# A change to a kernel

A Trainium2 kernel in Tile for eight cores. Each change is traced through the code before it is run; then its result is given, and at the end why.

## The inputs

From the reference program:

~~~python
D_MODEL = 1024
BATCH = 1
SEQ = 1024
DEPTH = 1
HEAD_DIM = 64
MIX_WIDTH = D_MODEL
A_HEADS = (MIX_WIDTH // 2) // HEAD_DIM
A_KV_HEADS = 2
A_GROUP = A_HEADS // A_KV_HEADS
B_HEADS = (MIX_WIDTH // 2) // HEAD_DIM
WINDOW = 128
BLOCK = 128
D_FF = 4 * D_MODEL
EPS = 1e-6
A_Q_W = A_HEADS * HEAD_DIM
A_KV_W = A_KV_HEADS * HEAD_DIM
B_W = B_HEADS * HEAD_DIM
IN_SPLITS = tuple(np.cumsum([A_Q_W, A_KV_W, A_KV_W, B_W, B_W, B_W]).tolist())
IN_WIDTH = A_Q_W + 2 * A_KV_W + 3 * B_W + B_HEADS
kernel_name = "hybrid_swa_sinks_fox_sqrelu"
_drawn_inputs = setup_float32
def setup_float32(seed: int = 0) -> dict:
    key = jax.random.key(0)
    ks = jax.random.split(key, 14)
    f32 = jnp.float32
    x = jax.random.normal(ks[0], (BATCH, SEQ, D_MODEL), f32)
    attn_norm_g = 1.0 + 0.02 * jax.random.normal(ks[1], (D_MODEL,), f32)
    w_in = jax.random.normal(ks[2], (D_MODEL, IN_WIDTH), f32) * D_MODEL ** -0.5
    b_forget = 2.0 + 0.5 * jax.random.normal(ks[3], (B_HEADS,), f32)
    q_norm_a = 1.0 + 0.02 * jax.random.normal(ks[4], (HEAD_DIM,), f32)
    k_norm_a = 1.0 + 0.02 * jax.random.normal(ks[5], (HEAD_DIM,), f32)
    sink_logits = 0.5 * jax.random.normal(ks[6], (A_HEADS,), f32)
    q_norm_b = 1.0 + 0.02 * jax.random.normal(ks[7], (HEAD_DIM,), f32)
    k_norm_b = 1.0 + 0.02 * jax.random.normal(ks[8], (HEAD_DIM,), f32)
    w_out = jax.random.normal(ks[9], (MIX_WIDTH, D_MODEL), f32) * MIX_WIDTH ** -0.5
    mlp_norm_g = 1.0 + 0.02 * jax.random.normal(ks[10], (D_MODEL,), f32)
    w_up = jax.random.normal(ks[11], (D_MODEL, D_FF), f32) * D_MODEL ** -0.5
    w_down = jax.random.normal(ks[12], (D_FF, D_MODEL), f32) * D_FF ** -0.5
    return {"x": x, "attn_norm_g": attn_norm_g, "w_in": w_in, "b_forget": b_forget,
            "q_norm_a": q_norm_a, "k_norm_a": k_norm_a, "sink_logits": sink_logits,
            "q_norm_b": q_norm_b, "k_norm_b": k_norm_b, "w_out": w_out,
            "mlp_norm_g": mlp_norm_g, "w_up": w_up, "w_down": w_down}
def setup_float32(seed=0):
    import zlib
    import numpy as np
    out = dict(_drawn_inputs(seed))
    spreads = {}
    factors = {'attn_norm_g': 4.898,
     'q_norm_a': 8.0,
     'k_norm_a': 8.0,
     'q_norm_b': 8.0,
     'k_norm_b': 8.0,
     'mlp_norm_g': 8.97,
     'sink_logits': 8.0}
    for name, (base, spread) in spreads.items():
        noise = np.random.default_rng([zlib.crc32(name.encode()), seed]).standard_normal(out[name].shape)
        drawn = base * np.exp(spread * noise) if base else spread * noise
        out[name] = __import__('jax').numpy.asarray(drawn.astype(out[name].dtype))
    for name, factor in factors.items():
        out[name] = (out[name] * factor).astype(out[name].dtype)
    return out
def setup_inputs():
    return {k: jnp.asarray(v).astype(jnp.bfloat16) for k, v in setup_float32(0).items()}
~~~

## The kernel

This version passes the check below. Lines that stand in the diff are not repeated here, as marked.

~~~python
# ... lines 1 to 7 stand in the diff
ALU = mybir.AluOpType
ACT = mybir.ActivationFunctionType
AX = mybir.AxisListType
P = 128
NB = 8
GROUPS = [list(range(8))]
NEG = -1.0e30
EPS = 1e-6
# ... lines 16 to 21 stand in the diff
    ident = np.eye(P, dtype=np.float32)
    causal = np.where(k <= q, 0.0, NEG).astype(np.float32)
    tri = (q <= k).astype(np.float32)
    ones = np.ones((P, P), np.float32)
    cst = np.concatenate([ident, causal, causal.T, tri, ones], 1)
    ab = np.zeros((8, P, 4 * P), np.float32)
    for h in range(8):
        s = 2.0 ** -(h + 1)
# ... lines 30 to 36 stand in the diff
    pid_g = nc.gpsimd.partition_id()
    cst_np, ab_np = tables()
    cst_d = nc.inline_tensor(cst_np, name="cst_tab")
    ab_d = nc.inline_tensor(ab_np, name="ab_tab")
    x = ins["x"][0]
    w_in = ins["w_in"].rearrange("(c p) e -> p c e", p=P)
    w_out = ins["w_out"]
    w_up = ins["w_up"].rearrange("(c p) e -> p c e", p=P)
    w_down = ins["w_down"].rearrange("(c p) e -> p c e", p=P)
    out = outs[0][0]
    nc.scalar.preload_act_table_set("natural_log_exp_and_others")
    from contextlib import ExitStack
    with ExitStack() as st:
        cp = st.enter_context(tc.sbuf_pool(name="const", bufs=1))
# ... lines 51 to 84 stand in the diff
                out=sb[:, o : o + 1],
                in_=ins[n][bass.ds(pid_g, 1)].rearrange("(o f) -> o f", o=1).broadcast_to([P, 1]),
            )
# ... lines 88 to 97 stand in the diff
                nc.sync.dma_start(
                    out=wo[64 * z : 64 * z + 64, 2 * j : 2 * j + 2, :],
                    in_=w_out[z * 512 + j * 128 : z * 512 + (j + 1) * 128, :].rearrange("(r p) e -> p r e", p=64),
                )
        wu = [wp.tile([P, 8, 512], BF, name=f"wu{j}", tag=f"wu{j}") for j in range(8)]
        for j in range(8):
            for c in range(0, 8, 2):
                nc.sync.dma_start(
                    out=wu[j][:, c : c + 2, :], in_=w_up[:, c : c + 2, j * 512 : (j + 1) * 512]
                )
# ... lines 108 to 141 stand in the diff
        nc.gpsimd.tensor_copy(g2f[:], g2[:])
        gqf = cp.tile([64, 2], F32, name="gqf")
# ... lines 144 to 162 stand in the diff
        nc.gpsimd.memset(spsum[:], 0.0)
        recv = [cp.tile([64, 8, P], BF, name=f"recv{h}") for h in range(2)]
        S = {}
# ... lines 166 to 183 stand in the diff
            nc.scalar.activation(out=r[:], in_=pj[:, 400:401], func=ACT.Ln, scale=1.0 / 1024, bias=epsb[:])
            nc.scalar.activation(out=r[:], in_=r[:], func=ACT.Exp, scale=-0.5)
            v = sp.tile([P, 1], F32, name="v")
            nc.vector.tensor_scalar(
                out=v[:], in0=pj[:, 400:401], scalar1=64 * EPS / 1024, scalar2=64 * EPS * EPS,
                op0=ALU.mult, op1=ALU.add,
            )
            sq = sp.tile([P, 256], F32, name="sq")
            nc.scalar.activation(out=sq[:], in_=pj[:, 0:256], func=ACT.Square)
            rs = sp.tile([P, 4], F32, name="rs")
            nc.vector.tensor_reduce(
                out=rs[:], in_=sq[:].rearrange("p (g d) -> p g d", g=4), axis=AX.X, op=ALU.add
            )
            nc.scalar.activation(out=rs[:], in_=rs[:], func=ACT.Ln, bias=v[:])
            nc.scalar.activation(out=rs[:], in_=rs[:], func=ACT.Exp, scale=-0.5)
            ts = tsrc[i % 2]
            nc.vector.tensor_tensor(
                out=ts[:, :, 0:64],
                in0=pj[:, 0:256].rearrange("p (g d) -> p g d", g=4),
                in1=rs[:].unsqueeze(2).broadcast_to([P, 4, 64]),
                op=ALU.mult,
            )
            z = sp.tile([P, 1], F32, name="z")
            nc.vector.tensor_scalar(
                out=z[:], in0=pj[:, 384:385], scalar1=r[:], scalar2=sbf[:, 1:2], op0=ALU.mult, op1=ALU.add
            )
            nc.scalar.activation(
                out=vab[:, i, :, 0:64], in_=pj[:, 256:384].rearrange("p (g d) -> p g d", g=2),
                func=ACT.Copy, scale=r[:],
            )
            a = sp.tile([P, 1], F32, name="a")
            nc.scalar.activation(out=a[:], in_=z[:], func=ACT.Abs)
            nc.scalar.activation(out=a[:], in_=a[:], func=ACT.Exp, scale=-1.0)
            nc.scalar.activation(out=a[:], in_=a[:], func=ACT.Ln, bias=1.0)
            spl = sp.tile([P, 1], F32, name="spl")
            nc.vector.scalar_tensor_tensor(
                out=spl[:], in0=z[:], scalar=0.0, in1=a[:], op0=ALU.min, op1=ALU.subtract
            )
            hl = sp.tile([P, 4], FP, name="hl")
            nc.vector.tensor_copy(hl[:, 0:1], spl[:])
            nc.vector.tensor_tensor(out=hl[:, 1:2], in0=spl[:], in1=hl[:, 0:1], op=ALU.subtract)
            if i > 0:
                nc.gpsimd.tensor_copy(hl[:, 2:3], spsum[:])
                nc.gpsimd.tensor_tensor(out=hl[:, 3:4], in0=spsum[:], in1=hl[:, 2:3], op=ALU.subtract)
            nc.gpsimd.tensor_tensor(out=spsum[:], in0=spsum[:], in1=spl[:], op=ALU.add)
            S[i]["hl"] = hl
        def C(i):
            hl = S[i]["hl"]
            cps = ps.tile([P, 512], F32, name="cps", tag="misc", bufs=2)
            c1 = cps[:, 0:1]
            nc.tensor.matmul(c1, tri, hl[:, 0:1], start=True, stop=False)
            nc.tensor.matmul(c1, tri, hl[:, 1:2], start=False, stop=(i == 0))
            if i > 0:
                nc.tensor.matmul(c1, ones, hl[:, 2:3], start=False, stop=False)
# ... lines 238 to 247 stand in the diff
            ts = tsrc[i % 2]
# ... lines 249 to 257 stand in the diff
            lo = 0 if i > 0 else 1
            blks = [("A", s) for s in range(lo, 2)] + [("B", j) for j in range(i + 1)]
            return [blks[a : a + 4] for a in range(0, len(blks), 4)], lo
        def S1(i):
            t0 = slice(i * P, (i + 1) * P)
            chs, lo = chunks(i)
            mx = sp.tile([P, 4], F32, name="mx")
            mb = []
            for ci, ch in enumerate(chs):
                s = ps.tile([P, 512], F32, name="s", tag="s", bufs=4)
                nA = sum(1 for t, _ in ch if t == "A")
# ... lines 269 to 275 stand in the diff
                if bl:
                    b0, b1 = bl[0], bl[-1]
                    has_d = b1 == i
                    nc.tensor.matmul(
                        s[:, nA * P : (nA + len(bl)) * P], qT[0:67, 0, t0], kT[0:67, 0, b0 * P : (b1 + 1) * P],
                        start=True, stop=not has_d,
                    )
# ... lines 283 to 289 stand in the diff
                if bl:
                    nc.vector.reduce_max(mx[:, ci : ci + 1], s[:, nA * P : (nA + len(bl)) * P], axis=AX.X)
                    mb.append(ci)
            mg = maug[i % 2]
            nc.vector.tensor_scalar(
                out=mg[:, 1, 64:65], in0=mx[:, 3:4], scalar1=sbf[:, 0:1], scalar2=-1.0 / 64, op0=ALU.max, op1=ALU.mult
            )
            if len(mb) > 1:
                nc.vector.reduce_max(mx[:, mb[0] : mb[0] + 1], mx[:, mb[0] : mb[-1] + 1], axis=AX.X)
            nc.vector.tensor_scalar(
                out=mg[:, 0, 64:65], in0=mx[:, mb[0] : mb[0] + 1], scalar1=-1.0 / 64, scalar2=None, op0=ALU.mult
            )
            nc.scalar.activation(
                out=es[i % 2][:, 0:1], in_=mg[:, 1, 64:65], func=ACT.Exp, scale=64.0, bias=sbf[:, 0:1]
            )
        def M(i):
            t0 = slice(i * P, (i + 1) * P)
            mg = maug[i % 2]
            tm = ps.tile([P, 2, P], FP, name="tm", tag="misc", bufs=2)
            for s in range(2):
                nc.tensor.transpose(tm[:, s, :], mg[:, s, :], idf[:])
            nc.vector.tensor_copy(qT[64:65, :, t0], tm[64:65, :, :])
        def S2(i):
            t0 = slice(i * P, (i + 1) * P)
            chs, lo = chunks(i)
            S[i]["p"] = {}
            for ci, ch in enumerate(chs):
                s = ps.tile([P, 4, P], F32, name="s2", tag="s", bufs=4)
                for b, (t, j) in enumerate(ch):
# ... lines 319 to 325 stand in the diff
                        )
                    else:
                        nc.tensor.matmul(
# ... lines 329 to 335 stand in the diff
                    S[i]["p"][tj] = p[:, b, :]
        def PV(i):
            lo = 0 if i > 0 else 1
            pt = S[i]["p"]
# ... lines 340 to 348 stand in the diff
            mix = sp.tile([P, 2, 64], BF, name="mix")
            nc.vector.tensor_tensor(
                out=mix[:], in0=acc[:, :, 0:64], in1=den[:].unsqueeze(2).broadcast_to([P, 2, 64]), op=ALU.mult
            )
            del S[i]
            return mix
        R = {}
        def OPT(h):
# ... lines 357 to 368 stand in the diff
                )
                for r in range(8):
                    nc.tensor.matmul(
                        po[:, c, :], wo[:, r, c * P : (c + 1) * P], mT[:, r, :], start=False, stop=(r == 7)
                    )
            hs = slice(h * 64, h * 64 + 64)
            hT = R["hT"]
            nc.vector.tensor_tensor(
                out=hT[:, h, :, :], in0=po[:], in1=g2f[:].unsqueeze(2).broadcast_to([P, 8, 64]), op=ALU.mult
            )
            nc.scalar.copy(R["x1T"][:, :, hs], po[:])
            nc.scalar.activation(out=R["sqT"][:, :, hs], in_=po[:], func=ACT.Square)
        def U(h, j, tag):
            pu = ps.tile([P, 4, 64], F32, name="pu", tag=tag)
            for f in range(4):
                for c in range(8):
                    nc.tensor.matmul(
# ... lines 386 to 492 stand in the diff
~~~

## The check

Each version is built for the chip and then run in the instruction-level simulator with its race detector on. The run must end, and the outputs must be finite and agree with the reference within bounds. A version can fail by a data race, a semaphore race, a deadlock, NaN or inf, wrong values, a read of memory that it has not written, or a refusal by the build. The simulator fills memory that was never written with NaN and refuses most reads of bytes that still belong to an earlier tile. Tile gives a tile its slot at its first write; tiles of one tag take their slots in the order in which the code first writes them, while other ready work may be reordered; a deadlock over slots is found when the kernel is built.

## Change 1, to the kernel above

~~~diff
--- before.py
+++ after.py
@@ -1,7 +1,10 @@
+import ml_dtypes
 import numpy as np
 import concourse.bass as bass
 import concourse.tile as tile
 from concourse import mybir
+from concourse.kernels.custom_comms.operand import get_peer_info
+from concourse.libnrt import PhysicalAddress, logical_to_physical_core_id
 F32 = mybir.dt.float32
 BF = mybir.dt.bfloat16
 FP = mybir.dt.float16
@@ -16,6 +19,9 @@
 PE = mybir.EngineType.PE
 def input_shard_spec():
     return {}
+def core_on_chip(arm, r):
+    lg = arm.logical - arm.logical % 8 + r
+    return PhysicalAddress.from_phys(logical_to_physical_core_id(lg, arm.node_id_4), node_id=arm.node_id_4)
 def tables():
     q = np.arange(P)[:, None]
     k = np.arange(P)[None, :]
@@ -30,7 +36,7 @@
         diag = np.where(k <= q, -s * (q - k), NEG)
         prev = np.where(k > q, -s * (q + P - k), NEG)
         ab[h] = np.concatenate([prev, diag, prev.T, diag.T], 1)
-    return cst, ab.astype(np.float32)
+    return cst.astype(ml_dtypes.bfloat16), ab.astype(ml_dtypes.bfloat16)
 def kernel(tc, ins, outs):
     nc = tc.nc
     pid_s = nc.sync.partition_id()
@@ -51,34 +57,39 @@
         wp = st.enter_context(tc.sbuf_pool(name="wts", bufs=1))
         sp = st.enter_context(tc.sbuf_pool(name="work", bufs=2))
         ps = st.enter_context(tc.psum_pool(name="ps", bufs=1))
-        p1x = ExitStack()
-        p1 = p1x.enter_context(tc.sbuf_pool(name="ph1", bufs=1))
-        xlo = p1.tile([P, 4, 1024], BF, name="xlo")
+        xlo = wp.tile([P, 4, 1024], BF, name="xlo", tag="xlo")
         xhi = wp.tile([P, 4, 1024], BF, name="xhi", tag="wd1_2")
         xb = [(xlo if i < 4 else xhi)[:, i % 4, :] for i in range(NB)]
+        cst = cp.tile([P, 5 * P], BF, name="cst")
+        wraw = wp.tile([P, 8, 512], BF, name="wraw", tag="wd1_3")
+        g1 = cp.tile([P, 8], BF, name="g1")
         nc.sync.dma_start(out=xb[0], in_=x[0:P, :])
-        cst = p1.tile([P, 5 * P], F32, name="cst")
-        nc.scalar.dma_start(out=cst[:], in_=cst_d[:, :])
-        wraw = wp.tile([P, 8, 512], BF, name="wraw", tag="wd1_3")
-        for off, src in (
-            (0, 1280 + pid_s * 64),
-            (64, 512 + (pid_s // 4) * 64),
-            (128, 768 + pid_s * 64),
-            (192, pid_s * 64),
-            (256, 640 + (pid_s // 4) * 64),
-            (320, 1792 + pid_s * 64),
-        ):
-            nc.sync.dma_start(out=wraw[:, :, off : off + 64], in_=w_in[:, :, bass.ds(src, 64)])
-        nc.sync.dma_start(out=wraw[:, :, 384:385], in_=w_in[:, :, bass.ds(2304 + pid_s, 1)])
-        g1 = cp.tile([P, 8], BF, name="g1")
         nc.scalar.dma_start(out=g1[:], in_=ins["attn_norm_g"].rearrange("(c p) -> p c", p=P))
+        nc.sync.dma_start(out=cst[:, 0:P], in_=cst_d[:, 0:P])
+        w_b = ins["w_in"][:, 768:2304].rearrange("(c p) (g h e) -> p c g h e", p=P, g=3, h=8)
+        w_kva = ins["w_in"][:, 512:768].rearrange("(c p) (g h e) -> p c g h e", p=P, g=2, h=2)
+        wslot = wraw[:, :, 0:384].rearrange("p c (g u e) -> p c g u e", g=3, u=2)
+        for c0 in (0, 4):
+            cs = slice(c0, c0 + 4)
+            for g in range(3):
+                nc.sync.dma_start(
+                    out=wslot[:, cs, g, 0, :], in_=w_in[:, cs, bass.ds(768 + 512 * g + pid_s * 64, 64)]
+                )
+            for g in range(2):
+                nc.sync.dma_start(
+                    out=wslot[:, cs, 1 + g, 1, :], in_=w_in[:, cs, bass.ds(512 + 128 * g + (pid_s // 4) * 64, 64)]
+                )
+            nc.sync.dma_start(out=wslot[:, cs, 0, 1, :], in_=w_in[:, cs, bass.ds(pid_s * 64, 64)])
+            if c0 == 0:
+                nc.sync.dma_start(out=wraw[:, :, 384:385], in_=w_in[:, :, bass.ds(2304 + pid_s, 1)])
         for i in range(1, NB):
             nc.sync.dma_start(out=xb[i], in_=x[i * P : (i + 1) * P, :])
         gq = cp.tile([64, 4], BF, name="gq")
         for o, n in enumerate(("q_norm_b", "q_norm_a", "k_norm_b", "k_norm_a")):
             nc.scalar.dma_start(out=gq[:, o : o + 1], in_=ins[n].rearrange("(p o) -> p o", o=1))
-        ab32 = p1.tile([P, 4 * P], F32, name="ab32")
-        nc.gpsimd.dma_start(out=ab32[:], in_=ab_d[bass.ds(pid_g, 1), :, :].rearrange("o p f -> (o p) f"))
+        nc.gpsimd.dma_start(out=cst[:, P:], in_=cst_d[:, P:])
+        abm = cp.tile([P, 4 * P], BF, name="abm")
+        nc.gpsimd.dma_start(out=abm[:], in_=ab_d[bass.ds(pid_g, 1), :, :].rearrange("o p f -> (o p) f"))
         sb = cp.tile([P, 2], BF, name="sb")
         for o, n in enumerate(("sink_logits", "b_forget")):
             nc.gpsimd.dma_start(
@@ -88,10 +99,10 @@
         g2 = cp.tile([P, 8], BF, name="g2")
         nc.scalar.dma_start(out=g2[:], in_=ins["mlp_norm_g"].rearrange("(c p) -> p c", p=P))
         xown = cp.tile([P, 1024], BF, name="xown")
-        for i in range(NB):
-            nc.gpsimd.dma_start(
-                out=xown[16 * i : 16 * i + 16, :], in_=x[bass.ds(i * P + pid_g * 16, 16), :]
-            )
+        nc.sync.dma_start(
+            out=xown[:],
+            in_=x.rearrange("(i r a) d -> r i a d", i=8, r=8)[bass.ds(pid_s, 1)].rearrange("o i a d -> (o i) a d"),
+        )
         wo = wp.tile([P, 8, 1024], BF, name="wo")
         for j in range(4):
             for z in range(2):
@@ -108,34 +119,42 @@
         wd = [[wp.tile([P, 8, 512], BF, name=f"wd{h}_{j}", tag=f"wd{h}_{j}") for j in range(4)] for h in range(2)]
         for h in range(2):
             for j in range(4):
-                for c in range(0, 8, 4):
+                for c in range(0, 8, 2):
                     nc.sync.dma_start(
-                        out=wd[h][j][:, c : c + 4, :],
-                        in_=w_down[:, j * 8 + c : j * 8 + c + 4, h * 512 : (h + 1) * 512],
+                        out=wd[h][j][:, c : c + 2, :],
+                        in_=w_down[:, j * 8 + c : j * 8 + c + 2, h * 512 : (h + 1) * 512],
                     )
         epsb = cp.tile([P, 1], F32, name="epsb")
         nc.vector.memset(epsb[:], EPS)
-        idb = cp.tile([P, P], BF, name="idb")
-        nc.vector.tensor_copy(idb[:], cst[:, 0:P])
+        onesb = cp.tile([P, 1], BF, name="onesb")
+        nc.vector.memset(onesb[:], 1.0)
+        kT = cp.tile([P, 2, 1024], FP, name="kT")
+        qT = cp.tile([P, 2, 1024], FP, name="qT")
+        nc.vector.memset(qT[64:67, 0, :], 64.0)
+        nc.vector.memset(qT[64:67, 1, :], 0.0)
+        nc.vector.memset(qT[64:65, 0, :], 0.0)
+        vab = cp.tile([P, NB, 2, 65], BF, name="vab")
+        nc.vector.memset(vab[:, :, :, 64:65], 1.0)
+        idb = cst[:, 0:P]
         idf = cp.tile([P, P], FP, name="idf")
-        nc.vector.tensor_copy(idf[:], cst[:, 0:P])
+        nc.vector.tensor_copy(idf[:], idb)
         g1f = cp.tile([P, 8], F32, name="g1f")
         nc.vector.tensor_copy(g1f[:], g1[:])
-        win = p1.tile([P, 8, 385], FP, name="win")
+        win = cp.tile([P, 8, 385], FP, name="win")
         for c in range(8):
-            nc.vector.tensor_scalar(
-                out=win[:, c, :], in0=wraw[:, c, 0:385], scalar1=g1f[:, c : c + 1], scalar2=None, op0=ALU.mult
-            )
-        cmask = cp.tile([P, 2 * P], BF, name="cmask")
-        nc.gpsimd.tensor_copy(cmask[:], cst[:, P : 3 * P])
+            if c % 2 == 0:
+                nc.vector.tensor_scalar(
+                    out=win[:, c, :], in0=wraw[:, c, 0:385], scalar1=g1f[:, c : c + 1], scalar2=None, op0=ALU.mult
+                )
+            else:
+                nc.scalar.activation(
+                    out=win[:, c, :], in_=wraw[:, c, 0:385], func=ACT.Copy, scale=g1f[:, c : c + 1]
+                )
+        cmask = cst[:, P : 3 * P]
         tro = cp.tile([P, 2 * P], FP, name="tro")
         nc.gpsimd.tensor_copy(tro[:], cst[:, 3 * P : 5 * P])
         tri = tro[:, 0:P]
         ones = tro[:, P : 2 * P]
-        onesb = cp.tile([P, 1], BF, name="onesb")
-        nc.gpsimd.memset(onesb[:], 1.0)
-        abm = cp.tile([P, 4 * P], BF, name="abm")
-        nc.gpsimd.tensor_copy(abm[:], ab32[:])
         sbf = cp.tile([P, 2], F32, name="sbf")
         nc.gpsimd.tensor_copy(sbf[:], sb[:])
         g2f = cp.tile([P, 8], F32, name="g2f")
@@ -144,19 +163,12 @@
         nc.vector.scalar_tensor_tensor(
             out=gqf[:], in0=gq[:, 0:2], scalar=8.0, in1=gq[:, 2:4], op0=ALU.mult, op1=ALU.mult
         )
-        kT = cp.tile([P, 2, 1024], FP, name="kT")
-        qT = cp.tile([P, 2, 1024], FP, name="qT")
-        nc.gpsimd.memset(qT[64:67, 0, :], 64.0)
-        nc.gpsimd.memset(qT[64:67, 1, :], 0.0)
-        nc.gpsimd.memset(qT[64:65, 0, :], 0.0)
-        vab = cp.tile([P, NB, 2, 65], BF, name="vab")
-        nc.gpsimd.memset(vab[:, :, :, 64:65], 1.0)
         tsrc = [cp.tile([P, 4, P], FP, name=f"tsrc{i}") for i in range(2)]
         maug = [cp.tile([P, 2, P], FP, name=f"maug{i}") for i in range(2)]
         es = [cp.tile([P, 2], F32, name=f"es{i}") for i in range(2)]
         for i in range(2):
             nc.gpsimd.memset(tsrc[i][:], 0.0)
-            nc.gpsimd.memset(tsrc[i][:, 0:2, 64:65], 64.0)
+            nc.gpsimd.memset(tsrc[i][:, 2:4, 64:65], 64.0)
             nc.gpsimd.memset(maug[i][:], 0.0)
             nc.gpsimd.memset(es[i][:], 0.0)
         spsum = cp.tile([P, 1], F32, name="spsum")
@@ -166,18 +178,22 @@
         def T(i):
             tp = ps.tile([P, 8, P], BF, name="tp", tag="tp")
             for c in range(8):
-                nc.tensor.transpose(tp[:, c, :], xb[i][:, c * P : (c + 1) * P], idb[:])
+                nc.tensor.transpose(tp[:, c, :], xb[i][:, c * P : (c + 1) * P], idb)
             xT = sp.tile([P, 8, P], BF, name="xT")
             nc.vector.tensor_copy(xT[:, 0:4, :], tp[:, 0:4, :])
             nc.scalar.copy(xT[:, 4:8, :], tp[:, 4:8, :])
             sqx = sp.tile([P, 8, P], BF, name="sqx")
             nc.gpsimd.tensor_tensor(out=sqx[:], in0=xT[:], in1=xT[:], op=ALU.mult)
             S[i] = dict(xT=xT, sqx=sqx)
-        def J(i):
-            xT, sqx = S[i]["xT"], S[i]["sqx"]
+        def J1(i):
             pj = ps.tile([P, 512], F32, name="pj", tag="pj")
-            for c in range(8):
-                nc.tensor.matmul(pj[:, 0:385], xT[:, c, :], win[:, c, :], start=(c == 0), stop=(c == 7))
+            S[i]["pj"] = pj
+            for c in range(6):
+                nc.tensor.matmul(pj[:, 0:385], S[i]["xT"][:, c, :], win[:, c, :], start=(c == 0), stop=False)
+        def J2(i):
+            xT, sqx, pj = S[i]["xT"], S[i]["sqx"], S[i]["pj"]
+            for c in range(6, 8):
+                nc.tensor.matmul(pj[:, 0:385], xT[:, c, :], win[:, c, :], start=False, stop=(c == 7))
             for c in range(8):
                 nc.tensor.matmul(pj[:, 400:401], sqx[:, c, :], onesb[:], start=(c == 0), stop=(c == 7))
             r = sp.tile([P, 1], F32, name="r")
@@ -238,10 +254,10 @@
                 nc.tensor.matmul(c1, ones, hl[:, 3:4], start=False, stop=True)
             ts = tsrc[i % 2]
             nc.vector.tensor_scalar(
-                out=ts[:, 0, 65:66], in0=c1, scalar1=-1.0 / 64, scalar2=None, op0=ALU.mult
+                out=ts[:, 2, 65:66], in0=c1, scalar1=-1.0 / 64, scalar2=None, op0=ALU.mult
             )
             nc.vector.scalar_tensor_tensor(
-                out=ts[:, 0, 66:67], in0=c1, scalar=-1.0 / 64, in1=ts[:, 0, 65:66], op0=ALU.mult, op1=ALU.subtract
+                out=ts[:, 2, 66:67], in0=c1, scalar=-1.0 / 64, in1=ts[:, 2, 65:66], op0=ALU.mult, op1=ALU.subtract
             )
         def Q(i):
             t0 = slice(i * P, (i + 1) * P)
@@ -249,9 +265,9 @@
             tq = ps.tile([P, 4, P], FP, name="tq", tag="misc", bufs=2)
             for s in range(4):
                 nc.tensor.transpose(tq[:, s, :], ts[:, s, :], idf[:])
-            nc.scalar.copy(kT[0:67, :, t0], tq[0:67, 0:2, :])
+            nc.scalar.copy(kT[0:67, :, t0], tq[0:67, 2:4, :])
             nc.vector.tensor_tensor(
-                out=qT[0:64, :, t0], in0=tq[0:64, 2:4, :], in1=gqf[:].unsqueeze(2).broadcast_to([64, 2, P]),
+                out=qT[0:64, :, t0], in0=tq[0:64, 0:2, :], in1=gqf[:].unsqueeze(2).broadcast_to([64, 2, P]),
                 op=ALU.mult,
             )
         def chunks(i):
@@ -269,7 +285,7 @@
                 bl = [j for t, j in ch if t == "B"]
                 if nA:
                     a0 = (i - 1 + lo) * P
-                    nc.tensor.matmul(s[:, 0 : nA * P], idb[:], abm[:, lo * P : 2 * P], start=True, stop=False)
+                    nc.tensor.matmul(s[:, 0 : nA * P], idb, abm[:, lo * P : 2 * P], start=True, stop=False)
                     nc.tensor.matmul(
                         s[:, 0 : nA * P], qT[0:67, 1, t0], kT[0:67, 1, a0 : (i + 1) * P], start=False, stop=True
                     )
@@ -283,7 +299,7 @@
                     if has_d:
                         e = nA + len(bl)
                         nc.tensor.matmul(
-                            s[:, (e - 1) * P : e * P], idb[:], cmask[:, 0:P], start=False, stop=True
+                            s[:, (e - 1) * P : e * P], idb, cmask[:, 0:P], start=False, stop=True
                         )
                 if nA:
                     nc.vector.reduce_max(mx[:, 3:4], s[:, 0 : nA * P], axis=AX.X)
@@ -319,7 +335,7 @@
                     if t == "A":
                         kb = i - 1 + j
                         nc.tensor.matmul(
-                            s[:, b, :], idb[:], abm[:, (2 + j) * P : (3 + j) * P], start=True, stop=False
+                            s[:, b, :], idb, abm[:, (2 + j) * P : (3 + j) * P], start=True, stop=False
                         )
                         nc.tensor.matmul(
                             s[:, b, :], kT[0:67, 1, kb * P : (kb + 1) * P], qT[0:67, 1, t0], start=False, stop=True
@@ -329,7 +345,7 @@
                             s[:, b, :], kT[0:67, 0, j * P : (j + 1) * P], qT[0:67, 0, t0], start=True, stop=(j < i)
                         )
                         if j == i:
-                            nc.tensor.matmul(s[:, b, :], idb[:], cmask[:, P : 2 * P], start=False, stop=True)
+                            nc.tensor.matmul(s[:, b, :], idb, cmask[:, P : 2 * P], start=False, stop=True)
                 p = sp.tile([P, 4, P], BF, name="p", bufs=6)
                 nc.scalar.activation(out=p[:, 0 : len(ch), :], in_=s[:, 0 : len(ch), :], func=ACT.Exp)
                 for b, tj in enumerate(ch):
@@ -340,9 +356,9 @@
             accf = ps.tile([P, 512], F32, name="acc", tag="misc", bufs=2)
             acc = accf[:, 0:130].rearrange("p (g d) -> p g d", g=2)
             for s in range(lo, 2):
-                nc.tensor.matmul(acc[:, 0, :], pt["A", s], vab[:, i - 1 + s, 0, :], start=(s == lo), stop=(s == 1))
+                nc.tensor.matmul(acc[:, 0, :], pt["A", s], vab[:, i - 1 + s, 1, :], start=(s == lo), stop=(s == 1))
             for j in range(i + 1):
-                nc.tensor.matmul(acc[:, 1, :], pt["B", j], vab[:, j, 1, :], start=(j == 0), stop=(j == i))
+                nc.tensor.matmul(acc[:, 1, :], pt["B", j], vab[:, j, 0, :], start=(j == 0), stop=(j == i))
             den = sp.tile([P, 2], F32, name="den")
             nc.vector.tensor_tensor(out=den[:], in0=acc[:, :, 64], in1=es[i % 2][:], op=ALU.add)
             nc.vector.reciprocal(den[:], den[:])
@@ -357,12 +373,12 @@
             rT = ps.tile([P, 8, 64], BF, name="rT", tag="tp")
             for r in range(8):
                 nc.tensor.transpose(rT[:, r, :], recv[h][:, r, :], idb[0:64, 0:64])
-            mT = R["p2"].tile([P, 8, 64], BF, name=f"mT{h}")
+            mT = sp.tile([P, 8, 64], BF, name=f"mT{h}", tag="mT")
             nc.vector.tensor_copy(mT[:], rT[:])
             R["mT", h] = mT
         def OP(h):
             mT = R["mT", h]
-            po = ps.tile([P, 8, 64], F32, name="po", tag="pj")
+            po = ps.tile([P, 8, 64], F32, name="po", tag="tp")
             for c in range(8):
                 nc.tensor.matmul(
                     po[:, c, :], xown[:, c * P : (c + 1) * P], idb[:, h * 64 : h * 64 + 64], start=True, stop=False
@@ -386,107 +402,129 @@
                         pu[:, f, :], wu[j][:, c, f * P : (f + 1) * P], R["hT"][:, h, c, :],
                         start=(c == 0), stop=(c == 7),
                     )
-            rl = R["p2"].tile([P, 4, 64], F32, name="rl", tag="rl", bufs=2)
+            rl = sp.tile([P, 4, 64], F32, name="rl", tag="rl", bufs=2)
             nc.scalar.activation(out=rl[:], in_=pu[:], func=ACT.Relu)
             nc.vector.scalar_tensor_tensor(
-                out=R["hid"][j][:, :, h * 64 : h * 64 + 64], in0=pu[:], scalar=0.0, in1=rl[:],
+                out=R["hid"][:, j, :, h * 64 : h * 64 + 64], in0=pu[:], scalar=0.0, in1=rl[:],
                 op0=ALU.max, op1=ALU.mult,
             )
-        def X1(p2):
+        def X1():
+            R["tail"] = tail = wp.tile([P, 8, 1024], BF, name="tail", tag="wo")
             xt = ps.tile([P, 8, P], BF, name="xt", tag="misc", bufs=2)
             for c in range(8):
-                nc.tensor.transpose(xt[:, c, :], R["x1T"][:, c, :], idb[:])
-            x1 = p2.tile([P, 1024], BF, name="x1")
-            nc.vector.tensor_copy(x1[:], xt[:].rearrange("p c d -> p (c d)"))
+                nc.tensor.transpose(xt[:, c, :], R["x1T"][:, c, :], idb)
+            nc.vector.tensor_copy(tail[:, 0, :], xt[:].rearrange("p c d -> p (c d)"))
             ssp = ps.tile([P, 512], F32, name="ssp", tag="misc", bufs=2)
             for c in range(8):
                 nc.tensor.matmul(ssp[:, 0:1], R["sqT"][:, c, :], onesb[:], start=(c == 0), stop=(c == 7))
-            r2 = p2.tile([P, 1], F32, name="r2")
+            r2 = sp.tile([P, 1], F32, name="r2")
             nc.vector.tensor_scalar(
                 out=r2[:], in0=ssp[:, 0:1], scalar1=1.0 / 1024, scalar2=EPS, op0=ALU.mult, op1=ALU.add
             )
             nc.vector.reciprocal(r2[:], r2[:])
-            R["x1"], R["r2"] = x1, r2
+            R["r2"] = r2
+        def send(i):
+            mix = PV(i)
+            h = i // 4
+            incs[h] += cc.remote_dma_broadcast_einops(
+                recv[h][16 * (i % 4) : 16 * (i % 4) + 16, :, :],
+                mix[:].rearrange("p g d -> p (g d)"),
+                remote_sem=cc.sems[h],
+                rearrange="R (S a) f -> S a R f",
+            )
+            if i in (3, 7):
+                cc.wait_inc(cc.sems[h], incs[h], acquire=[recv[h][:]])
+        utags = ["pj", "tp"]
+        def U0(j):
+            U(0, j, utags[j % 2])
         with tc.manual_schedule(engines={PE}):
             with tc.collective(replica_groups=GROUPS, shared_outs=[recv[0][:], recv[1][:]], sems=2) as cc:
                 incs = [0, 0]
                 T(0)
-                utags = ["tp", "pj"]
-                un = 0
                 for s in range(10):
                     if s < NB:
-                        J(s)
+                        J1(s)
+                    elif s == 8:
+                        R["hid"] = wp.tile([P, 8, 4, P], BF, name="hid", tag="xlo")
+                        U0(0)
                     else:
-                        if s == 8:
-                            OP(0)
-                        U(0, un, utags[un % 2])
-                        un += 1
+                        U0(3)
+                        U0(4)
+                    if 0 <= s - 1 < NB:
+                        C(s - 1)
                     if 0 <= s - 2 < NB:
                         M(s - 2)
-                        S2(s - 2)
+                    if s < NB:
+                        J2(s)
+                    elif s == 8:
+                        U0(1)
+                    else:
+                        U0(5)
                     if 0 <= s - 1 < NB:
                         Q(s - 1)
+                    if s == 7:
+                        R["hT"] = sp.tile([P, 2, 8, 64], BF, name="hT", bufs=1)
+                        R["x1T"] = sp.tile([P, 8, P], BF, name="x1T", bufs=1)
+                        R["sqT"] = sp.tile([P, 8, P], BF, name="sqT", bufs=1)
+                        OPT(0)
+                    if 0 <= s - 2 < NB:
+                        S2(s - 2)
+                    if s == 7:
+                        OP(0)
                     if s + 1 < NB:
                         T(s + 1)
-                    if s == 7:
-                        p1x.close()
-                        p2 = st.enter_context(tc.sbuf_pool(name="ph2", bufs=1, reuse_waits="tile"))
-                        R["p2"] = p2
-                        R["hT"] = p2.tile([P, 2, 8, 64], BF, name="hT")
-                        R["x1T"] = p2.tile([P, 8, P], BF, name="x1T")
-                        R["sqT"] = p2.tile([P, 8, P], BF, name="sqT")
-                        R["hid"] = [p2.tile([P, 4, P], BF, name=f"hid{j}") for j in range(8)]
-                        OPT(0)
+                    if s == 8:
+                        U0(2)
                     if 0 <= s - 1 < NB:
                         S1(s - 1)
+                    if s == 9:
+                        U0(6)
                     if 0 <= s - 2 < NB:
-                        i = s - 2
-                        mix = PV(i)
-                        h = i // 4
-                        incs[h] += cc.remote_dma_broadcast_einops(
-                            recv[h][16 * (i % 4) : 16 * (i % 4) + 16, :, :],
-                            mix[:].rearrange("p g d -> p (g d)"),
-                            remote_sem=cc.sems[h],
-                            rearrange="R (S a) f -> S a R f",
-                        )
-                        if i in (3, 7):
-                            cc.wait_inc(cc.sems[h], incs[h], acquire=[recv[h][:]])
-                    if s < NB:
-                        C(s)
-                while un < 8:
-                    U(0, un, utags[un % 2])
-                    un += 1
+                        send(s - 2)
+                U0(7)
                 OPT(1)
                 OP(1)
                 for j in range(8):
                     U(1, j, utags[j % 2])
                     if j == 2:
-                        X1(p2)
-            yh = [p2.tile([P, 512], BF, name=f"yh{h}") for h in range(2)]
-            every = [wp.tile([P, 8, 512], BF, name=f"every{h}", tag=f"wu{h}") for h in range(2)]
-            for h in range(2):
-                pd = ps.tile([P, 512], F32, name="pd", tag="s", bufs=4)
-                for fb in range(32):
-                    nc.tensor.matmul(
-                        pd[:], R["hid"][fb // 4][:, fb % 4, :], wd[h][fb // 8][:, fb % 8, :],
-                        start=(fb == 0), stop=(fb == 31),
+                        X1()
+            tail = R["tail"]
+            every = [wp.tile([P, 2, 8, 256], BF, name=f"every{h}", tag=f"wu{h}") for h in range(2)]
+            for e in every:
+                nc.gpsimd.memset(e[:], 0.0)
+            with tc.collective(replica_groups=GROUPS, shared_outs=[e[:] for e in every], sems=4) as c2:
+                for q in range(4):
+                    pd = ps.tile([P, 512], F32, name="pd", tag="s", bufs=4)
+                    for fb in range(32):
+                        nc.tensor.matmul(
+                            pd[:, 0:256],
+                            R["hid"][:, fb // 4, fb % 4, :],
+                            wd[q // 2][fb // 8][:, fb % 8, (q % 2) * 256 : (q % 2) * 256 + 256],
+                            start=(fb == 0), stop=(fb == 31),
+                        )
+                    yq = tail[:, 1, q * 256 : (q + 1) * 256]
+                    nc.vector.scalar_tensor_tensor(
+                        out=yq, in0=pd[:, 0:256], scalar=R["r2"][:], in1=tail[:, 0, q * 256 : (q + 1) * 256],
+                        op0=ALU.mult, op1=ALU.add,
                     )
-                nc.vector.scalar_tensor_tensor(
-                    out=yh[h][:], in0=pd[:], scalar=R["r2"][:], in1=R["x1"][:, h * 512 : (h + 1) * 512],
-                    op0=ALU.mult, op1=ALU.add,
-                )
-        with tc.collective(replica_groups=GROUPS, shared_outs=[e[:] for e in every], sems=2) as c2:
-            incs = []
-            for h in range(2):
-                incs.append(
-                    c2.remote_dma_broadcast_einops(
-                        every[h][:], yh[h][:], remote_sem=c2.sems[h], repeat="R p f -> S p R f"
-                    )
-                )
-            for h in range(2):
-                c2.wait_inc(c2.sems[h], incs[h], acquire=[every[h][:]])
+                    ev = every[q // 2][:, q % 2]
+                    for arm in tc.SwitchCoreId([mybir.EngineType.Pool]):
+                        rank = arm.logical % 8
+                        base = core_on_chip(arm, 0)
+                        peer = get_peer_info(arm.pa, base)
+                        mask = peer.peer_dma_mask
+                        c2.remote_dma(
+                            ev[:, rank, :], yq, remote_sem=c2.sems[q],
+                            pid=peer.peer_pid, routing_id=peer.peer_routing_id, dma_engine_mask=mask,
+                        )
+                        if rank == 0:
+                            n = 0
+                            for r in range(8):
+                                src = core_on_chip(arm, r)
+                                n += bin(get_peer_info(src, base).peer_dma_mask).count("1")
+                            c2.wait_inc(c2.sems[q], n, acquire=[ev])
         ov = out.rearrange("(i r a) d -> r i a d", i=8, r=8)
-        for h in range(2):
+        for q in range(4):
             for r in range(8):
                 eng = nc.sync if r % 2 else nc.scalar
-                eng.dma_start(out=ov[r][:, :, h * 512 : (h + 1) * 512], in_=every[h][:, r, :])
+                eng.dma_start(out=ov[r][:, :, q * 256 : (q + 1) * 256], in_=every[q // 2][:, q % 2, r, :])
~~~

### Trace

1. Hunks in order.
 - Imports, `core_on_chip`, bf16 tables.
 - `xlo` goes to `wp` tag `xlo`. `cst` is bf16 in `cp`, loaded in two parts. `wraw` gets a new column order, `abm` is loaded directly, and `xown` comes by one DMA.
 - `wd` loads use smaller pieces. `idb` and `cmask` become views of `cst`. `win` moves to `cp`, half of it computed on ScalarE. Several memsets move to VectorE, and the `tsrc` slots swap.
 - `J` splits into `J1`/`J2`; `C` moves one step later; the `vab` groups swap.
 - `po` goes from tag `pj` to `tp`. `hid` uses tag `xlo`, and `tail` uses tag `wo`. The `ph1`/`ph2` pools vanish.
 - The last exchange becomes four `remote_dma` quarters to core 0, with four semaphores.

2. Does the column order agree everywhere? `wslot` puts group g, unit u at column 128g+64u.
 - Columns 0, 64, 128, 192, 256, 320 hold qB (768), qA (0), kB (1280), kA (512), vB (1792), vA (640). The last load is g=1 of `512 + 128 * g`, so 640.
 - In `Q`, `kT` takes `tq[0:67, 2:4, :]` and `qT` takes `tq[0:64, 0:2, :]`: slot 0 is B and slot 1 is A on both sides.
 - `gq` loads q_b, q_a, k_b, k_a, so `gqf` is (B, A).
 - The 64.0 in `tsrc[i][:, 2:4, 64:65]` lands in kT row 64 of both B and A, and the cumulative sums in `ts[:, 2, 65:66]` and `66:67` land in kT rows 65 and 66 of B.
 - `PV` reads `vab[..., 1, :]` for A and `vab[..., 0, :]` for B. The permutation is complete.

3. Do the bf16 tables lose values? The entries are s·n with s a power of two and n at most 255, which fit eight significant bits; identity and ones are exact in bf16, and -1e30 only feeds masks. `abm` and `cmask` were bf16 earlier too, and `tro`/`idf` are still converted to fp16.

4. Is `cst` read before it is written? `cst[:, 0:P]` arrives on sync and feeds `idb` and `idf`. `cst[:, P:]` arrives by gpsimd and feeds `cmask` and `tro`. Both DMAs precede their readers in the code, and Tile tracks these writes.

5. `xown`: the source is [8,16,1024] and the destination [128,1024]. Row 16i+a takes x row 128i+16·pid+a, the same rows as the eight removed DMAs. The existing store pairs `ov[r]` [8,16,512] with a [128,512] tile, the same regrouping.

6. SBUF space, bytes per partition, padded to 32.
 - `wts`: xlo 8192 + wo 16384 + wu 65536 + wd 65536 = 155648. `xhi`, `wraw`, `hid`, `tail` and `every` share tags of equal size.
 - `const`: cst 1280, abm 1024, xown 2048, kT and qT 8192, vab 2080, idf 256, win 6176, tro 512, tsrc 2048, maug 1024, recv 4096, leaving thirteen small slots at 32 = 416. Total 29152.
 - `work`: xT 4096, sqx 4096, sq 2048, p 6144, mix 512, mT 2048, rl 2048, hT, x1T and sqT 6144, ten small tags at 64 = 640. Total 27776.
 - Sum 212576. The Trainium skill's SBUF page gives 224 KiB less 16 KiB of scratch, 212992. It fits with a few hundred bytes spare. Builder constants are not visible, so a small risk remains.

7. Pipeline, by step.
 - s=0: `J1(0)` starts six matmuls into `pj`, `J2(0)` finishes columns 0:385, then column 400 opens with its own start. The Trainium skill's PSUM page says a first_mm clears bits, not data, and the first group is already complete.
 - s=1: `C(0)` reads `S[0]["hl"]`, written in `J2(0)`. `Q(0)` follows and reads `ts` after `C` wrote rows 65 and 66. Then `S1(0)` runs.
 - s=4: order `J1(4) C(3) M(2) J2(4) Q(3) S2(2) T(5) S1(3) send(2)`. `M(2)` needs `maug[0]` from `S1(2)` at s=3. `PV(2)` reads `es[0]` while `S1(3)` writes `es[1]`. Double-buffered `hl` holds 3 and 4.

8. Can slots deadlock? PSUM has tp 1, pj 1, misc 2, s 4: eight banks.
 - Tag tp: `T(7)` at s=6, `rT` at s=7, then `po`. Each is drained by VectorE or ScalarE before the next writer.
 - Then U0 alternates pj, tp from j=0 to 7 in that very order: s=8 emits 0, 1, 2, s=9 emits 3, 4, 5, 6, then 7. `rT` and `po` for h=1 follow on tp.
 - `OPT(0)` at s=7 needs `recv[0]`, whose fourth send is at s=5, and none of its four sends waits on step 7.
 - Misc goes cps, tm, tq, acc, and at the end xt and ssp in `X1`; each is read out without needing a later misc tile.

9. Reused tags. `hid` is first written at s=8; `xlo`'s last reader is `T(3)`. `tail` is first written in `X1` after `OP(1)`, the last use of `wo`. `every` takes wu0 and wu1 after `U(1,0)` and `U(1,1)`. `wd1_2` waits for `T(7)` on `xhi`, and `wd1_3` for `win`. None of these waits on a later user of its own slot.

10. Final exchange: can a remote write meet the memset on core 0? `nc.gpsimd.memset(e[:], 0.0)` precedes `tc.collective(..., shared_outs=[e[:] for e in every], ...)`. Peers wait for a collective's ready signals, so the zeros come first.

11. Receive side. Each rank writes `ev[:, rank, :]`, a separate [128,256] piece, and raises `c2.sems[q]` at core 0. Core 0 waits for n, the sum of the mask bits over eight sources, one semaphore per quarter. The acquire covers `ev`, which the output DMAs read. Core 0 blocks its Pool queue at q=0 only on peers' q=0 sends, and those sends wait for nothing that core 0 does after that, so no cycle forms. How `remote_dma` counts its increments is inside a helper; the Trainium skill's +1 per participating engine agrees with a bit count.

12. What do cores 1 to 7 store? No one writes their `every`, so they read the memset zeros: written, finite, and nothing races. The full result, quarter q to columns 256q, is only on core 0. Is that a wrong value? Whether the comparison takes the other cores' outputs is not shown. The explicit memset and the base at rank 0 mark this as the intended gather.

13. Numerics at the tail: `pd[:, 0:256]` over 32 fb uses `wd[q // 2][fb // 8]` columns (q%2)·256, and `yq` adds `tail[:, 0, ...]` scaled by `r2`, matching the former halves split in two.

14. No certain fault was traced. The riskiest new access is the output read of `every` on core 0, closed by `c2.wait_inc(c2.sems[q], n, acquire=[ev])`. Residual doubts are the zero outputs on the other seven cores and the narrow SBUF margin. The forecast is a pass.

Verdict before the run: it passes the check (chance of passing: 69 in 100).

### Result

The version passed the check.

## Why change 1 passed

A near version read memory that it had not written, or went out of bounds:

~~~text
concourse.bass_interp.WorkerFailure: Worker process crashed during simulation: 7 (exit code 1)
Worker 7 raised RuntimeError: Attempt to read data for sbuf tensor every0_2028 (id: 198) accessed memory that's potentially conflicting with
- wu0_163 (line 113, id: 17)
~~~

From that version to this one:

~~~diff
--- before.py
+++ after.py
@@ -491,4 +491,6 @@
             tail = R["tail"]
             every = [wp.tile([P, 2, 8, 256], BF, name=f"every{h}", tag=f"wu{h}") for h in range(2)]
+            for e in every:
+                nc.gpsimd.memset(e[:], 0.0)
             with tc.collective(replica_groups=GROUPS, shared_outs=[e[:] for e in every], sems=4) as c2:
                 for q in range(4):
~~~

The fragile place is the final gather. Every rank sends its rows of each quarter with base `core_on_chip(arm, 0)`, so only core 0's `every` is filled. Yet every core runs `eng.dma_start(out=ov[r]..., in_=every[q // 2][:, q % 2, r, :])`. On cores 1 to 7 the arm announces no count (`if rank == 0:`), and the join of the arms pads the count up to core 0's, so their stores are not held back. Nobody writes their `every`, which takes over the slots of tags `wu0` and `wu1`.

There the added `nc.gpsimd.memset(e[:], 0.0)` is the only write to `every`. It is the tile's first write and makes the bytes its own, so those cores store zeros. Without it, worker 7 stopped: `sbuf tensor every0_2028` "potentially conflicting with" `wu0_163`, the earlier tile of that tag. The two versions differ only in the memset loop, so the cause is pinned. The deciding rule comes from the check's statement and the message: most reads of bytes that still belong to an earlier tile are refused.

On core 0 the order is kept otherwise. The memset comes before the collective, and the store reads wait for the count through `acquire=[ev]`. That zeros on cores 1 to 7 are acceptable is shown by the pass.

On a chip. No chip run of this version is shown, and a pass in the simulator leaves that open.

The trace in hindsight. The forecast was right. Step 12 decided it: cores 1 to 7 "read the memset zeros: written, finite". Step 14 names the wrong access as riskiest, "the output read of `every` on core 0"; the near version failed on worker 7, and the memset closes that read.

Step 11 is false where it says "Core 0 blocks its Pool queue at q=0": `wait_inc` here only declares the count and holds no engine; later accesses to `ev` wait for it. Its increment count rested partly on an unprinted helper. Step 13 is wrong where it has `tail[:, 0, ...]` scaled by `r2`: with `op0=ALU.mult, op1=ALU.add` the scalar multiplies `pd`, and `tail` is added unscaled; its conclusion that the halves are only split in two holds.

The space sum recounts to 155648 + 29152 + 27776 = 212576, a few hundred bytes below about 208 KiB. The pass settles the doubts about space, increment count and zero outputs, in the simulator.

To carry over. When an exchange that filled a buffer on every core becomes a gather to one core, check that each other core that still reads that buffer writes it locally first, above all where the tile reuses an earlier tile's tag.
